# A change to a kernel

A Trainium2 kernel in raw Bass. Each change is traced through the code before it is run; then its result is given, and at the end why.

## The inputs

From the reference program:

~~~python
D_MODEL = 2048
BATCH = 1
SEQ = 256
DEPTH = 1
MIX_WIDTH = D_MODEL
RWKV_WIDTH = MIX_WIDTH // 2
RWKV_HEAD_DIM = 64
RWKV_HEADS = RWKV_WIDTH // RWKV_HEAD_DIM
DECAY_LORA = max(32, int(round(1.8 * RWKV_WIDTH ** 0.5 / 32)) * 32)
AAA_LORA = max(32, int(round(1.8 * RWKV_WIDTH ** 0.5 / 32)) * 32)
GATE_LORA = max(32, int(round(0.6 * RWKV_WIDTH ** 0.8 / 32)) * 32)
RWKV_COLS = 3 * RWKV_WIDTH + DECAY_LORA + AAA_LORA + GATE_LORA
DIFF_WIDTH = MIX_WIDTH - RWKV_WIDTH
DIFF_HEAD_DIM = 64
DIFF_V_DIM = 2 * DIFF_HEAD_DIM
DIFF_HEADS = DIFF_WIDTH // DIFF_V_DIM
DIFF_COLS = 3 * DIFF_WIDTH
IN_COLS = RWKV_COLS + DIFF_COLS
D_FF = 4 * D_MODEL
ROPE_THETA = 10000.0
Q_BLOCK = 128
LN_EPS = 1e-5
RWKV_GN_EPS = 64e-5
SUBLN_EPS = 1e-5
DEEPNORM_ALPHA = (2 * DEPTH) ** 0.25
DEEPNORM_BETA = (8 * DEPTH) ** -0.25
kernel_name = "hymba_rwkv7_diffattn_deepnorm"
~~~

The reference program's inputs, by name, type and shape:

~~~text
x: float32 [1, 256, 2048]
positions: int32 [1, 256]
w_in: float32 [1, 2048, 6432]
mu_shift: float32 [1, 3360]
rwkv_w0: float32 [1, 1024]
rwkv_w_up: float32 [1, 64, 1024]
rwkv_a0: float32 [1, 1024]
rwkv_a_up: float32 [1, 64, 1024]
rwkv_g_up: float32 [1, 160, 1024]
rwkv_k_k: float32 [1, 1024]
rwkv_k_a: float32 [1, 1024]
rwkv_r_k: float32 [1, 16, 64]
rwkv_gn_gain: float32 [1, 1024]
rwkv_gn_bias: float32 [1, 1024]
diff_lambda_q1: float32 [1, 64]
diff_lambda_k1: float32 [1, 64]
diff_lambda_q2: float32 [1, 64]
diff_lambda_k2: float32 [1, 64]
diff_subln_gain: float32 [1, 128]
w_out: float32 [1, 2048, 2048]
ln1_gain: float32 [1, 2048]
ln1_bias: float32 [1, 2048]
w_ff1: float32 [1, 2048, 8192]
w_ff2: float32 [1, 8192, 2048]
ln2_gain: float32 [1, 2048]
ln2_bias: float32 [1, 2048]
~~~

## The kernel

This version passes the check below. Parts that the changes do not touch are left out, as marked.

~~~python
import math
from contextlib import ExitStack
import numpy as np
import concourse.bass as bass
from concourse import mybir
ALU = mybir.AluOpType
ACT = mybir.ActivationFunctionType
F32 = mybir.dt.float32
F32R = mybir.dt.float32r
I32 = mybir.dt.int32
AX_X = mybir.AxisListType.X
P = 128
D = 2048
S = 256
TT_ = S // P
DFF = 4 * D
RW = D // 2
HD = 64
NB = RW // P
DH = 8
KT = D // P
C = 64
NC = S // C
LORA_W, LORA_A, LORA_G = 64, 64, 160
RCOLS = 3 * RW + LORA_W + LORA_A + LORA_G
# ... lines 26 to 31 left out
SLAB = 2048
G_LORA, N_LORA = 0, 3
G_MIX = G_LORA + N_LORA
N_QK = 8
N_MIX = 3 * RW // 256 + N_QK
PER = 5
G_VD = G_MIX + 2 * N_MIX
G_OUT = G_VD + 8
G_FF1 = G_OUT + KT
N_FF1 = DFF // 256
G_FF2 = G_FF1 + 2 * N_FF1
G_END = G_FF2 + DFF // P
NST, NHL = 4, 2
# ... lines 45 to 49 left out
C_SU, C_IU, C_ID, C_BD = 0, P, 2 * P, 3 * P
C_CSU, C_CIU, C_CID = 4 * P, 4 * P + C, 4 * P + 2 * C
C_SMALL = 4 * P + 3 * C
# ... lines 53 to 58 left out
def shape_constants():
    p, q = np.arange(P)[:, None], np.arange(P)[None, :]
    same = p // C == q // C
    out = np.zeros((P, C_ALL), np.float32)
    out[:, C_SU:C_SU + P] = same & (p < q)
    out[:, C_IU:C_IU + P] = same & (p <= q)
    out[:, C_ID:C_ID + P] = p == q
    out[:, C_BD:C_BD + P] = same
    r, e = p % C, np.arange(C)[None, :]
    out[:, C_CSU:C_CSU + C] = r < e
    out[:, C_CIU:C_CIU + C] = r <= e
    out[:, C_CID:C_CID + C] = r == e
    for n in range(6):
        m = 1 << n
        lower = (r // (2 * m) == e // (2 * m)) & (r // m % 2 == 1) & (e // m % 2 == 0)
        upper = (r // (2 * m) == e // (2 * m)) & (r // m % 2 == 0) & (e // m % 2 == 1)
        out[:, C_LEV + n * C:C_LEV + (n + 1) * C] = lower if n == 0 else lower | (r == e)
        if n == 0:
            out[:, C_LEV + 6 * C:C_LEV + 7 * C] = upper
    causal = np.where(q > p, NEG, 0.0)
    out[:, C_ATT:C_ATT + P] = causal
    out[:, C_ATT + 2 * P:C_ATT + 3 * P] = causal
    out[:C, C_SUMW + 14] = 1.0
    out[C:, C_SUMW + 15] = 1.0
    out[:, C_SUMW + 30 + 7] = 1.0
    for b in range(NB):
        at = C_SEL + b * P
        out[2 * b, at:at + C] = 1.0
        out[2 * b + 1, at + C:at + P] = 1.0
        out[b, at + NB * P:at + NB * P + P] = 1.0
    return out
def build(nc, t):
    ctx = ExitStack()
    with ctx:
        BASE, SL_BYTES = 16512, 8192
        SMALL = BASE + 25 * SL_BYTES
        def at(name, slot, shape, dtype=F32, byte=0):
            return nc.alloc_sbuf_tensor_at(name, shape, dtype, offset=BASE + slot * SL_BYTES + byte)
        def small(name, col, shape, dtype=F32):
            return nc.alloc_sbuf_tensor_at(name, shape, dtype, offset=SMALL + 4 * col)
        def sem(name):
            return ctx.enter_context(nc.semaphore(name))
        stage = [at(f"stage{i}", i, [P, SLAB]) for i in range(NST)]
        whi = [at(f"whi{i}", 4 + i, [P, SLAB], F32R) for i in range(NHL)]
        wlo = [at(f"wlo{i}", 6 + i, [P, SLAB], F32R) for i in range(NHL)]
        acthi = at("acthi", 8, [P, KT, S], F32R)
        actlo = at("actlo", 10, [P, KT, S], F32R)
# ... lines 106 to 124 left out
        yt = at("yt", 12, [P, KT, S])
# ... lines 126 to 148 left out
        gm = [at("gm0", 20, [P, NB, P]), at("gm1", 20, [P, NB, P], byte=4096), at("gm2", 11, [P, NB, P], byte=4096)]
# ... lines 150 to 152 left out
        ginv = at("ginv", 21, [2 * NB, S], byte=4096)
        sumg = at("sumg", 21, [P, 32], byte=5120)
        yf = at("yf", 20, [P, NB, S])
# ... lines 156 to 173 stand in the diff
        sums = small("sums", 1960, [P, 2, 4])
        coef = small("coef", 1968, [P, 2, 4])
        lam = small("lam", 1976, [P, 4])
        stats = [small("stats0", 1984, [P, 4, 6]), small("stats1", 1944, [P, 4, 6])]
        moments = [small("moments0", 2008, [P, 4]), small("moments1", 1968, [P, 4])]
        ps = ctx.enter_context(nc.psum_tensor("ps", [P, 8, 512], F32))
        s_stage = [sem(f"stage_loaded{i}") for i in range(NST)]
        s_hi, s_lo, s_used = sem("hi_ready"), sem("lo_ready"), sem("slab_used")
        s_free, s_mix = sem("acc_free"), sem("mix_scaled")
        s_x = [sem(f"x_loaded{i}") for i in range(4)]
        s_xhi, s_xlo = sem("act_hi_ready"), sem("act_lo_ready")
        s_cst, s_pos, s_attc, s_levc, s_gup = (
            sem("consts_loaded"), sem("positions_loaded"), sem("attention_consts_loaded"),
# ... lines 187 to 193 stand in the diff
        s_ang, s_sin, s_tab = sem("angle_step"), sem("sines_ready"), sem("rotary_tables_ready")
        s_rotc, s_rotm, s_rotd = sem("rot_copied"), sem("rot_multiplied"), sem("rotary_done")
        s_sq, s_ss, s_nrm = sem("kk_squares"), sem("kk_sums"), sem("kk_norms")
# ... lines 197 to 219 left out
            sem("norm_windows_loaded"), sem("sum_windows_loaded"), sem("head_rows_loaded"), sem("norm_rows_loaded"), sem("out_sums_read"),
            sem("heads_spread"), sem("gn_inverses"), sem("gn_spread"))
        s_mean, s_cen, s_gsq, s_var, s_sd, s_gn, s_gate, s_yg = (
# ... lines 223 to 233 stand in the diff
            return vec[:, v + n:v + n + 1]
        def vcol(v, blk):
            return vec[:, bass.ds(blk + v, 1)]
        def over(ap, n):
            return ap.unsqueeze(1).broadcast_to([ap.shape[0], n, ap.shape[1]])
        def f(ap):
            return ap.bitcast(F32)
        SU, IU, ID = cst[:, C_SU:C_SU + P], cst[:, C_IU:C_IU + P], cst[:, C_ID:C_ID + P]
# ... lines 242 to 254 left out
        READ = 6
# ... lines 256 to 259 left out
        def head_at(n, part):
            h, r = divmod(n - part, HEAD_STEPS)
            return h if r == 0 and 0 <= h < DH else None
        def updates(n):
            return sum(lev not in (0, READ) for lev, _ in STEPS[:n + 1])
# ... lines 265 to 274 stand in the diff
        def _(sp):
            def slab(n, k, src):
                if not (isinstance(n, int) and n < NST):
                    sp.wait_ge(s_lo, n - (NST - 1))
                sp.dma_start(stage[k % NST][:, :], src).then_inc(s_stage[k % NST], 16)
            def slabs(base, first, last, src):
                with sp.Fori(first, last) as i:
                    for k in range(4):
                        slab(i * 4 + (base + k), base + k, src[bass.ds(i * 4 + k, 1), :, :])
            def x_piece(j):
                sp.dma_start(xstage[:, 4 * j:4 * j + 4, :], t["xT"][:, 4 * j:4 * j + 4, :]).then_inc(s_x[j], 16)
            x_piece(0)
            slab(0, 0, t["w_in"][0])
            for j in range(1, 4):
# ... lines 289 to 294 stand in the diff
            sp.dma_start(cst[:, :], t["consts"][:, 0:C_SMALL]).then_inc(s_cst, 16)
            slab(3, 3, t["w_in"][3])
            sp.dma_start(posi[:, :], t["positions"].partition_broadcast(P)).then_inc(s_pos, 16)
            slabs(4, 0, (G_OUT - 4) // 4, t["w_in"][4:, :, :])
            for g in range(G_OUT // 4 * 4, G_OUT):
                slab(g, g, t["w_in"][g])
            sp.wait_ge(s_lo, G_OUT)
            sp.dma_start(amask[:, :], t["consts"][:, C_ATT:C_ATT + 3 * P]).then_inc(s_attc, 16)
            for j in range(4):
                sp.dma_start(lamv[:, j, :], t["lam"][j:j + 1, :].partition_broadcast(P)).then_inc(s_attc, 16)
# ... lines 305 to 308 left out
            sp.dma_start(sumw[:, :], t["consts"][:, C_SUMW:C_SUMW + 48]).then_inc(s_sumw, 16)
            sp.wait_ge(s_kb, 2)
            sp.dma_start(sel16[:, :, :], t["consts"][0:2 * NB, C_SEL:C_SEL + NB * P]
                         .rearrange("p (h q) -> p h q", q=P)).then_inc(s_sel16, 16)
            sp.dma_start(sumg[:, :], t["consts"][:, C_SUMW:C_SUMW + 32]).then_inc(s_sumg, 16)
            sp.wait_ge(s_sp, 2 * (NC - 1))
            sp.dma_start(gup[:, :, :], t["g_up"]).then_inc(s_gup, 16)
            sp.wait_ge(s_ydn, 4)
            for g in range(G_OUT, G_OUT + 4):
# ... lines 318 to 335 stand in the diff
            def mm(out, lhsT, rhs, start=True, stop=True):
                return pe.matmul(out, lhsT, rhs, start=start, stop=stop, skip_group_check=True)
            def halves_ready(g):
                pe.wait_ge(s_hi, g + 1)
                pe.wait_ge(s_lo, g + 1)
            def chunk(b0, g, k0, width=256, slabs=2, ready=None):
                kts = SLAB // width
                for s in range(slabs):
                    w = (k0 + s) % NHL
                    halves_ready(g + s)
                    for j in range(kts):
                        k = s * kts + j
                        if ready and k % 4 == 0:
                            pe.wait_ge(ready[0], ready[1] + k // 4)
                        for fb in range(width // P):
                            acc = ps[:, b0 + fb, 0:S]
                            cols = slice(j * width + fb * P, j * width + fb * P + P)
                            mm(acc, whi[w][:, cols], acthi[:, k, :], start=(k == 0), stop=False)
# ... lines 354 to 374 stand in the diff
            chunk(2, 2, 2, width=128, slabs=1)
            pe.wait_ge(s_cst, 16)
# ... lines 377 to 379 left out
            for a in range(TT_):
                for q in range(2):
                    mm(ps[:, 4 + 2 * a + q, :], wt[:, tok(a)], wup[:, 512 * q:512 * q + 512]).then_inc(s_z, 1)
            for n in range(2 * NB):
# ... lines 384 to 388 left out
                if n < NB:
                    mm(ps[:, bk, 0:S], aup[64:128, P * b:P * b + P], wa[64:128, :]).then_inc(s_item, 1)
# ... lines 391 to 395 left out
            with pe.Fori(0, NB // 4) as i:
                for jj in range(2):
                    for c in range(PER):
                        m, k0 = PER * jj + c, G_MIX + 2 * (PER * jj + c)
# ... lines 400 to 407 left out
            for m in range(2):
                pe.wait_ge(s_free, 2 + N_MIX - 1 + m)
                for s in range(4):
# ... lines 411 to 413 left out
                    for j in range(4):
                        k = 4 * s + j
                        for a in range(TT_):
                            acc = ps[:, 2 * m + a, :]
                            cols = slice(512 * j, 512 * j + 512)
# ... lines 419 to 528 left out
            for n in range(12):
                src = [lambda b: krv[:, 2 * NB + b, :], lambda b: bt[:, b, :], lambda b: ki[:, b, :]][n // 4]
# ... lines 531 to 654 left out
            gate(3)
            pe.wait_ge(s_sel16, 16)
# ... lines 657 to 704 stand in the diff
                return act.activation(out, in_, func, **kw)
            def hi(g, k0):
                act.wait_ge(s_stage[k0 % NST], (g - k0) * 4 + 16 * (k0 // NST + 1))
                if not (isinstance(g, int) and g < 2):
                    act.wait_ge(s_used, g - 1)
# ... lines 710 to 716 stand in the diff
            x_hi(0)
            hi(0, 0)
            for j in range(1, 4):
                x_hi(j)
            hi(1, 1)
            hi(2, 2)
            act.wait_ge(s_vec, 1)
            act.wait_ge(s_used, 2)
            A(wa[:, :], ps[:, 0, 0:S], ACT.Copy, scale=col(V_OMMU, 24))
            A(sg[0][:, :], ps[:, 1, 0:S], ACT.Copy, scale=col(V_OMMU, 25)).then_inc(s_mix, 1)
# ... lines 727 to 729 left out
            act.wait_ge(s_used, 3)
            A(sg[1][:, :], ps[:, 2, 0:S], ACT.Copy, scale=col(V_OMMU, 26)).then_inc(s_mix, 1)
# ... lines 732 to 737 left out
            for n in range(2 * NB):
                b, bk = n % NB, 4 + n % 4
                act.wait_ge(s_item, n + 1)
                if n < NB:
                    A(bt[:, b, :], ps[:, bk, 0:S], ACT.Sigmoid, bias=col(V_A0, b)).then_inc(s_itemd, 1)
# ... lines 743 to 751 left out
            with act.Fori(0, NB // 4) as i:
                for jj in range(2):
                    for c in range(PER):
                        m, k0 = PER * jj + c, G_MIX + 2 * (PER * jj + c)
                        p0 = 2 * (m % 2)
                        hi(i * (4 * PER) + (k0 + 2), k0 + 2)
                        if c == 1:
                            act.wait_ge(s_free, i * (2 * PER) + (PER * jj + 3))
                            for fb in range(2):
                                b = i * 4 + (2 * jj + fb)
                                last = A(sqt[:, fb, :], krv[:, bass.ds(b, 1), :].squeeze(1), ACT.Square,
                                         scale=vcol(V_KK, b))
# ... lines 764 to 769 left out
                        if c < 3:
                            for fb in range(2):
                                blk = i * 4 + (NB * c + 2 * jj + fb)
                                last = A(krv[:, bass.ds(blk, 1), :].squeeze(1), ps[:, p0 + fb, 0:S], ACT.Copy,
                                         scale=vcol(V_OMMU, blk))
# ... lines 775 to 794 left out
            def probs(h):
# ... lines 796 to 798 left out
                for c in range(2):
                    for a in range(TT_):
                        o = (0, P)[a]
                        last = A(pr[:, c, o:o + P * (a + 1)], sm[:, c, o:o + P * (a + 1)], ACT.Exp,
                                 scale=HD ** -0.5, bias=nmx[:, 0, 2 * c + a:2 * c + a + 1],
# ... lines 804 to 841 left out
            for g in range(4):
                if g % 2 == 0:
                    act.wait_ge(s_z1p, g // 2 + 1)
                A(z1[:, 2 * g:2 * g + 2, :, :].rearrange("p b a q -> p (b a q)"), ps[:, 4 * (g // 2) + 2 + g % 2, :],
                  ACT.Copy).then_inc(s_z1, 1)
            for c in range(NC):
                a, cb = c // 2, C * (c % 2)
                for G in range(2):
                    act.wait_ge(s_u, 2 * c + G + 1)
                    A(um[cb:cb + C, 4 * G:4 * G + 4, a, :],
                      ps[cb:cb + C, 3 * G + 1, :].rearrange("p (b q) -> p b q", b=4), ACT.Copy).then_inc(s_uc, 1)
            def copied(g):
                act.wait_ge(s_y, 2 * (g // 2) + 2)
                A(yf[:, 2 * g:2 * g + 2, :].rearrange("p b (a c q) -> p c (b a) q", a=TT_, c=2),
                  banks(4 + 2 * (g // 2), 2, 256 * (g % 2), 256 * (g % 2) + 256).rearrange("p c (u q) -> p c u q", q=C),
                  ACT.Copy).then_inc(s_yc, 1)
# ... lines 858 to 867 left out
            hi(G_OUT, G_OUT)
            squared(3)
            act.wait_ge(s_var, 1)
# ... lines 871 to 903 stand in the diff
                if not last:
                    hi(i * 4 + (k0 + 3), k0 + 3)
                act.wait_ge(s_used, i * 4 + (k0 + 2))
                A(hid[:, bass.ds(i * 4 + 2 * k, 2), :], ps[:, 2 * k:2 * k + 2, 0:S], ACT.Relu).then_inc(s_relu, 1)
            with act.Fori(0, N_FF1 // 2 - 1) as i:
# ... lines 909 to 929 stand in the diff
            def lo(g, k0):
                dve.wait_ge(s_hi, g + 1)
                if not (isinstance(g, int) and g < 2):
                    dve.wait_ge(s_used, g - 1)
                TTn(wlo[k0 % NHL][:, :], stage[k0 % NST][:, :], f(whi[k0 % NHL][:, :]), ALU.subtract
                    ).then_inc(s_lo, 1)
            def mix(out, acc, mu):
                return STT(out[:, 1:S], acc[:, 0:S - 1], mu, out[:, 1:S], ALU.mult, ALU.add)
            def x_lo(j):
                dve.wait_ge(s_xhi, j + 1)
                TTn(actlo[:, 4 * j:4 * j + 4, :], xstage[:, 4 * j:4 * j + 4, :], f(acthi[:, 4 * j:4 * j + 4, :]),
                    ALU.subtract).then_inc(s_xlo, 1)
# ... lines 942 to 947 left out
            dve.wait_ge(s_vecl, 16)
            TS(vec[:, V_OMMU:V_OMMU + 27], vec[:, V_MU:V_MU + 27], -1.0, 1.0, ALU.mult, ALU.add)
            TS(vec[:, V_OMKA:V_OMKA + 8], vec[:, V_KA:V_KA + 8], -1.0, 1.0, ALU.mult, ALU.add)
            TS(vec[:, V_G08:V_G08 + 1], vec[:, V_SG:V_SG + 1], 1.0 - LAMBDA_INIT, None, ALU.mult).then_inc(s_vec, 1)
# ... lines 952 to 986 left out
            with dve.Fori(0, NB // 4) as i:
                for jj in range(2):
                    def pair(x, o=0):
# ... lines 990 to 993 left out
                    for c in range(PER):
                        m, k0 = PER * jj + c, G_MIX + 2 * (PER * jj + c)
# ... lines 996 to 1138 left out
            for c in range(NC):
# ... lines 1140 to 1149 left out
                for G in range(2):
# ... lines 1151 to 1155 left out
                    else:
                        TTn(st[c + 1][:, bs, :], pp, st[c][:, bs, :], ALU.add).then_inc(s_stm, 1)
                        dve.wait_ge(s_stm, 2 * (c - 1) + G + 1)
                        TTn(st[c + 1][:, bs, :], st[c + 1][:, bs, :], gm[c][:, bs, :], ALU.mult).then_inc(s_st, 1)
            def centred(g):
                y512 = yf[:, 2 * g:2 * g + 2, :].rearrange("p b q -> p (b q)")
                dve.wait_ge(s_mean, g + 1)
                STT(y512, ps[:, g, :], -1.0 / HD, y512, ALU.mult, ALU.add).then_inc(s_cen, 1)
            def finished(g):
                bl = slice(2 * g, 2 * g + 2)
                dve.wait_ge(s_bc, g + 1)
                TTn(yf[:, bl, :], yf[:, bl, :], ps[:, g, :].rearrange("p (b q) -> p b q", b=2), ALU.mult).then_inc(s_gn, 1)
# ... lines 1168 to 1177 left out
                last.then_inc(s_yg, 1)
            for g in range(4):
                centred(g)
            dve.wait_ge(s_sd, 1)
            dve.reciprocal(ginv[:, :], ginv[:, :]).then_inc(s_ginv, 1)
            def split(src, n, h, used):
# ... lines 1184 to 1203 stand in the diff
                chain += 1
# ... lines 1205 to 1249 stand in the diff
                if not last:
                    lo(i * 4 + (k0 + 3), k0 + 3)
                dve.wait_ge(s_relu, i * 2 + (k + 1))
                h2 = hid[:, bass.ds(i * 4 + 2 * k, 2), :]
                TTn(h2, ps[:, 2 * k:2 * k + 2, 0:S], h2, ALU.mult).then_inc(s_ff, 1)
            with dve.Fori(0, N_FF1 // 2 - 1) as i:
# ... lines 1256 to 1274 stand in the diff
            with pool.Fori(0, NB // 2) as j:
                def pair(x):
                    return x[:, bass.ds(j * 2, 2), :]
                kk, bb, kb_, e = pair(krv), pair(bt), pair(ki), pair(e2)
                kt = kr[:, bass.ds(j * 2, 2), :, 0, :]
                pool.wait_ge(s_kk, j + 1)
                PT(bb, bb, kk, ALU.mult).then_inc(s_pl, 1)
                PT(kt, kt, kk.rearrange("p b (a q) -> p b a q", a=TT_), ALU.mult).then_inc(s_pl, 1)
                pool.wait_ge(s_pl, j * 4 + 2)
                PT(bb, bb, e, ALU.mult).then_inc(s_pl, 1)
                PT(kb_, kb_, e, ALU.mult).then_inc(s_pl, 1)
# ... lines 1286 to 1292 left out
            for c in range(3):
# ... lines 1294 to 1297 left out
                PT(gm[c][:, :, :], over(BD, NB), gam[:, :, c:c + 1].broadcast_to([P, NB, P]), ALU.mult
                   ).then_inc(s_gm, 1)
            pool.wait_ge(s_hi, G_OUT + 1)
# ... lines 1301 to 1320 stand in the diff
    w_in = a["w_in"][0]
    def cut(w, c0, width, slabs):
        piece = w[:, c0:c0 + width].reshape(slabs, KT // slabs, P, width)
        return piece.transpose(0, 2, 1, 3).reshape(slabs, P, -1)
    slabs = [cut(w_in, 3 * RW, 256, 2), cut(w_in, RCOLS - P, P, 1)]
    for j in range(RW // 256):
# ... lines 1327 to 1329 left out
    ff1 = np.concatenate([cut(a["w_ff1"][0], 256 * j, 256, 2) for j in range(N_FF1)])
    def blocks(v):
        return np.asarray(v).reshape(-1, P).T
    mu = a["mu_shift"][0]
    inv_freq = np.float32(10000.0) ** (-np.arange(0, HD, 2, dtype=np.float32) / np.float32(HD))
    vecs = np.concatenate([
        blocks(mu[RW:2 * RW]), blocks(mu[0:RW]), blocks(mu[2 * RW:3 * RW]),
        blocks(mu[3 * RW:3 * RW + 2 * P]), blocks(mu[RCOLS - P:RCOLS]),
        blocks(a["rwkv_k_k"][0]), blocks(a["rwkv_k_a"][0]), blocks(a["rwkv_r_k"][0].reshape(-1)),
        blocks(a["rwkv_a0"][0]), blocks(a["rwkv_gn_gain"][0]), blocks(a["rwkv_gn_bias"][0]),
        a["diff_subln_gain"][0].reshape(P, 1),
        np.tile(inv_freq, 4).reshape(P, 1).astype(np.float32),
# ... lines 1342 to 1347 stand in the diff
    gup[P - (LORA_G - P):, 1, :] = g_up[P:LORA_G]
    x = a["x"][0]
# ... lines 1350 to 1357 stand in the diff
    }
    return {k: np.ascontiguousarray(v) for k, v in out.items()}
# ... lines 1360 to 1370 left out
~~~

## The check

Each version is built for the chip and then run in the instruction-level simulator with its race detector on. The run must end, and the outputs must be finite and agree with the reference within bounds. A version can fail by a data race, a semaphore race, a deadlock, NaN or inf, wrong values, a read of memory that it has not written, or a refusal by the build. The simulator fills memory that was never written with NaN and refuses most reads of bytes that still belong to an earlier tile.

## Change 1, to the kernel above

~~~diff
--- before.py
+++ after.py
@@ -156,18 +156,20 @@
         gup = at("gup", 10, [P, 2, RW])
         gsq = at("gsq", 24, [P, NB, S])
         xres = at("xres", 22, [P, TT_, D])
-        gain1 = at("gain1", 14, [P, D])
-        bias1 = at("bias1", 15, [P, D])
+        x1f = at("x1f", 14, [P, KT, S])
+        gain1 = at("gain1", 12, [P, D])
+        bias1 = at("bias1", 13, [P, D])
         hid = at("hid", 14, [P, DFF // P, S])
-        gain2 = at("gain2", 12, [P, D])
-        bias2 = at("bias2", 13, [P, D])
+        gain2 = at("gain2", 8, [P, D])
+        bias2 = at("bias2", 9, [P, D])
         cst = small("cst", 0, [P, C_SMALL])
+        lncol = small("lncol", C_SMALL, [P, 2, KT])
         vec = small("vec", 768, [P, V_ALL])
         wt = small("wt", 888, [65, S])
         wa = small("wa", 888 + 256, [P, S])
         sg = [small(f"sg{i}", 888 + 512 + 256 * i, [P, S]) for i in range(2)]
-        shi = [small(f"shi{i}", 888 + 256 * i, [P, S], F32R) for i in range(2)]
-        slo = [small(f"slo{i}", 888 + 512 + 256 * i, [P, S], F32R) for i in range(2)]
+        shi = [at(f"shi{i}", 24, [P, 2, S], F32R, byte=2048 * i) for i in range(2)]
+        slo = [at(f"slo{i}", 24, [P, 2, S], F32R, byte=4096 + 2048 * i) for i in range(2)]
         gam = small("gam", 1912, [P, NB, NC])
         mx = small("mx", 1944, [P, 2, 4])
         nmx = small("nmx", 1952, [P, 2, 4])
@@ -187,7 +189,7 @@
             sem("level_masks_loaded"), sem("gate_up_loaded"))
         s_ln1c, s_ln2c, s_xres, s_out = (
             sem("ln1_vectors_loaded"), sem("ln2_vectors_loaded"), sem("x_reloaded"), sem("output_stored"))
-        s_vecl = sem("vectors_loaded")
+        s_vecl, s_lncol = sem("vectors_loaded"), sem("ln1_columns_loaded")
         s_vec, s_lup = sem("vectors_ready"), sem("lora_weights_loaded")
         s_lora, s_z, s_sig = sem("lora_activated"), sem("decay_logits"), sem("decay_sigmoid")
         s_item, s_itemd, s_gam = sem("rate_or_cumsum"), sem("rate_or_cumsum_done"), sem("chunk_decay_kept")
@@ -223,11 +225,11 @@
             sem("gn_means"), sem("gn_centred"), sem("gn_squares"), sem("gn_vars"), sem("gn_roots"),
             sem("gn_step"), sem("gate_ready"), sem("rwkv_out_ready"))
         s_ahi, s_alo = sem("moving_hi_ready"), sem("moving_lo_ready")
-        s_row, s_ln, s_std, s_rs, s_nrmq, s_gq, s_lnd, s_lnp, s_lnk = (
-            sem("row_sums_ready"), sem("ln_moments"), sem("ln_roots"), sem("ln_scales"), sem("ln_normalised"),
+        s_row, s_ln, s_std, s_rs, s_nrmq, s_nrmd, s_gq, s_lnd, s_lnp, s_lnk = (
+            sem("row_sums_ready"), sem("ln_moments"), sem("ln_roots"), sem("ln_scales"), sem("ln_normalised"), sem("ln_normalised_vector"),
             sem("ln_gained"), sem("ln_done_vector"), sem("ln_done_pool"), sem("ln_chain"))
         s_pg = sem("ln_gained_pool")
-        s_xt, s_x1h, s_x1l = sem("x1_transposed"), sem("x1_hi"), sem("x1_lo")
+        s_xt, s_x1h, s_x1f, s_x1l = sem("x1_transposed"), sem("x1_hi"), sem("x1_scaled"), sem("x1_lo")
         s_relu, s_ff = sem("relu_ready"), sem("hidden_ready")
         block = ctx.enter_context(nc.Block())
         def col(v, n=0):
@@ -265,10 +267,14 @@
         def level_before(n):
             lev, s = STEPS[n]
             return STEPS.index((lev - 1, s))
-        def ln_done(eng, n, a, q):
-            eng.wait_ge((s_lnp, s_lnd)[a], 4 * n + q + 1)
+        HALF = D // 2
+        BY_POOL, BY_VECTOR = ((0, 0), (0, 1), (1, 0)), ((0, 2), (0, 3), (1, 1), (1, 2), (1, 3))
+        def xt_bank(pair):
+            return (2, 3, 4, 5, 6, 7, 2, 3)[pair]
         def hr(hp):
             return slice(HD * hp, HD * hp + HD)
+        def quarter(q):
+            return slice(512 * q, 512 * q + 512)
         def tok(a):
             return slice(P * a, P * a + P)
         @block.sync
@@ -289,6 +295,7 @@
                 x_piece(j)
             slab(1, 1, t["w_in"][1])
             sp.dma_start(vec[:, 0:V_IN], t["vecs"]).then_inc(s_vecl, 16)
+            sp.dma_start(lncol[:, :, :], t["ln1_cols"]).then_inc(s_lncol, 16)
             slab(2, 2, t["w_in"][2])
             sp.dma_start(wup[:, :], t["w_up"]).then_inc(s_lup, 16)
             sp.dma_start(aup[64:128, :], t["a_up"]).then_inc(s_lup, 16)
@@ -318,18 +325,23 @@
                 slab(g, g, t["w_out"][g - G_OUT])
             sp.wait_ge(s_y, 4)
             sp.dma_start(xres[:, :, :], t["x"].rearrange("(a p) d -> p a d", p=P)).then_inc(s_xres, 16)
+            slabs(G_OUT + 4, 0, KT // 4 - 1, t["w_out"][4:, :, :])
+            slabs(G_FF1, 0, 1, t["w_ff1"])
+            sp.wait_ge(s_alo, KT)
             sp.dma_start(gain1[:, :], t["ln1_gain"].partition_broadcast(P)).then_inc(s_ln1c, 16)
             sp.dma_start(bias1[:, :], t["ln1_bias"].partition_broadcast(P)).then_inc(s_ln1c, 16)
-            slabs(G_OUT + 4, 0, KT // 4 - 1, t["w_out"][4:, :, :])
-            slabs(G_FF1, 0, N_FF1 // 2, t["w_ff1"])
+            slabs(G_FF1, 1, N_FF1 // 2, t["w_ff1"])
+            slabs(G_FF2, 0, 2, t["w_ff2"])
+            sp.wait_ge(s_used, G_FF2)
             sp.dma_start(gain2[:, :], t["ln2_gain"].partition_broadcast(P)).then_inc(s_ln2c, 16)
             sp.dma_start(bias2[:, :], t["ln2_bias"].partition_broadcast(P)).then_inc(s_ln2c, 16)
-            slabs(G_FF2, 0, DFF // P // 4, t["w_ff2"])
-            for a in range(TT_):
-                for q in range(4):
-                    ln_done(sp, 1, a, q)
-                    cols = slice(512 * q, 512 * q + 512)
-                    sp.dma_start(t["out"][tok(a), cols], xres[:, a, cols]).then_inc(s_out, 16)
+            slabs(G_FF2, 2, DFF // P // 4, t["w_ff2"])
+            for a, q in ((0, 0), (0, 2), (0, 1), (0, 3), (1, 1), (1, 0), (1, 2), (1, 3)):
+                if (a, q) in BY_POOL:
+                    sp.wait_ge(s_lnp, 8 + BY_POOL.index((a, q)) + 1)
+                else:
+                    sp.wait_ge(s_lnd, BY_VECTOR.index((a, q)) + 1)
+                sp.dma_start(t["out"][tok(a), quarter(q)], xres[:, a, quarter(q)]).then_inc(s_out, 16)
             sp.wait_ge(s_out, 16 * 4 * TT_)
         @block.tensor
         def _(pe):
@@ -354,21 +366,21 @@
                             mm(acc, whi[w][:, cols], actlo[:, k, :], start=False, stop=False)
                             last = mm(acc, wlo[w][:, cols], acthi[:, k, :], start=False, stop=(k == KT - 1))
                     last.then_inc(s_used, 1)
-            def rows(g, k0, n, first, last_, each=False):
-                w, h = k0 % NHL, n % 2
+            def rows(g, k0, n, h, first, last_, each=False):
+                w, b = k0 % NHL, n % 2
                 halves_ready(g)
-                outs = [(a, q) for a in range(TT_) for q in range(4)]
-                if isinstance(g, int) and g == G_OUT:
-                    outs = [(a, q) for q in range(4) for a in range(TT_)]
-                for a, q in outs:
-                    if isinstance(g, int) and g == G_OUT:
+                order = [(a, q, kk) for kk in range(2) for q in range(2) for a in range(TT_)]
+                if each:
+                    order = [(a, q, kk) for a in range(TT_) for q in range(2) for kk in range(2)]
+                for a, q, kk in order:
+                    if isinstance(g, int) and g == G_OUT and kk == 0 and a == 0:
                         pe.wait_ge(s_yg, q + 1)
-                    acc = ps[:, 4 * a + q, :]
-                    cols = slice(512 * q, 512 * q + 512)
-                    mm(acc, shi[h][:, tok(a)], whi[w][:, cols], start=first, stop=False)
-                    mm(acc, slo[h][:, tok(a)], whi[w][:, cols], start=False, stop=False)
-                    last = mm(acc, shi[h][:, tok(a)], wlo[w][:, cols], start=False, stop=last_)
-                    if each and (a, q) != (TT_ - 1, 3):
+                    acc = ps[:, 4 * a + 2 * h + q, :]
+                    cols = slice(HALF * kk + 512 * q, HALF * kk + 512 * q + 512)
+                    mm(acc, shi[b][:, kk, tok(a)], whi[w][:, cols], start=(first and kk == 0), stop=False)
+                    mm(acc, slo[b][:, kk, tok(a)], whi[w][:, cols], start=False, stop=False)
+                    last = mm(acc, shi[b][:, kk, tok(a)], wlo[w][:, cols], start=False, stop=(last_ and kk == 1))
+                    if each and kk == 1 and (a, q) != (TT_ - 1, 1):
                         last.then_inc(s_row, 1)
                 last.then_inc(s_used, 1)
             chunk(0, 0, 0, ready=(s_xlo, 1))
@@ -657,48 +669,64 @@
             pe.wait_ge(s_ginv, 1)
             for g in range(4):
                 spread(g)
-            for n in range(4):
+            for n in range(KT):
                 pe.wait_ge(s_ahi, n + 1)
                 pe.wait_ge(s_alo, n + 1)
-                rows(G_OUT + n, G_OUT + n, n, n == 0, False)
-            with pe.Fori(1, KT // 4 - 1) as i:
-                for k in range(4):
-                    pe.wait_ge(s_ahi, i * 4 + (k + 1))
-                    pe.wait_ge(s_alo, i * 4 + (k + 1))
-                    rows(i * 4 + (G_OUT + k), G_OUT + k, k, False, False)
-            for n in range(KT - 4, KT):
-                pe.wait_ge(s_ahi, n + 1)
-                pe.wait_ge(s_alo, n + 1)
-                rows(G_OUT + n, G_OUT + n, n, False, n == KT - 1, each=(n == KT - 1))
-            for n in range(8):
-                a, j = n // 4, n % 4
-                ln_done(pe, 0, a, j)
-                for q in range(4):
-                    k = 4 * j + q
-                    last = pe.transpose(ps[:, n, P * q:P * q + P], xres[:, a, P * k:P * k + P], ID)
-                last.then_inc(s_xt, 1)
-            pe.wait_ge(s_x1h, 4)
-            chunk(0, G_FF1, G_FF1, ready=(s_x1l, 5))
+                h, kp = divmod(n, KT // 2)
+                if kp == 0 and h:
+                    pe.wait_ge(s_yg, 4)
+                rows(G_OUT + n, G_OUT + n, n, h, kp == 0, kp == KT // 2 - 1, each=(kp == KT // 2 - 1))
+            def turn(a, pair):
+                pe.wait_ge((s_nrmq, s_nrmd)[a], pair // 2 + 1)
+                for kk in range(2):
+                    o, k = S * kk + P * a, 2 * pair + kk
+                    last = pe.transpose(ps[:, xt_bank(pair), o:o + P], xres[:, a, P * k:P * k + P], ID)
+                if a:
+                    last.then_inc(s_xt, 1)
+            for pair in range(4):
+                turn(0, pair)
+            for pair in range(4):
+                turn(1, pair)
+            for s in range(2):
+                w = (G_FF1 + s) % NHL
+                halves_ready(G_FF1 + s)
+                for j in range(8):
+                    k = 8 * s + j
+                    if k == 4 or k == 8:
+                        for a in range(TT_):
+                            turn(a, k // 2 + 2)
+                            turn(a, k // 2 + 3)
+                    pe.wait_ge(s_x1l, k + 1)
+                    for fb in range(2):
+                        acc = ps[:, fb, 0:S]
+                        cols = slice(256 * j + fb * P, 256 * j + fb * P + P)
+                        mm(acc, whi[w][:, cols], acthi[:, k, :], start=(k == 0), stop=False)
+                        mm(acc, whi[w][:, cols], actlo[:, k, :], start=False, stop=False)
+                        last = mm(acc, wlo[w][:, cols], acthi[:, k, :], start=False, stop=(k == KT - 1))
+                last.then_inc(s_used, 1)
             chunk(2, G_FF1 + 2, G_FF1 + 2)
             with pe.Fori(1, N_FF1 // 2) as i:
                 for k in range(2):
                     pe.wait_ge(s_ff, i * 2 + (k - 1))
                     chunk(2 * k, i * 4 + (G_FF1 + 2 * k), G_FF1 + 2 * k)
-            pe.wait_ge(s_ff, N_FF1)
-            NF = DFF // P
-            for n in range(4):
-                pe.wait_ge(s_ahi, KT + n + 1)
-                pe.wait_ge(s_alo, KT + n + 1)
-                rows(G_FF2 + n, G_FF2 + n, n, n == 0, False)
-            with pe.Fori(1, NF // 4 - 1) as i:
-                for k in range(4):
-                    pe.wait_ge(s_ahi, i * 4 + (KT + k + 1))
-                    pe.wait_ge(s_alo, i * 4 + (KT + k + 1))
-                    rows(i * 4 + (G_FF2 + k), G_FF2 + k, k, False, False)
-            for n in range(NF - 4, NF):
-                pe.wait_ge(s_ahi, KT + n + 1)
-                pe.wait_ge(s_alo, KT + n + 1)
-                rows(G_FF2 + n, G_FF2 + n, n, False, n == NF - 1, each=(n == NF - 1))
+            NG = DFF // P // 4
+            for h in range(2):
+                pe.wait_ge(s_ff, N_FF1 - 1 + h)
+                g0 = h * NG // 2
+                for n in range(4 * g0, 4 * g0 + 4):
+                    pe.wait_ge(s_ahi, KT + n + 1)
+                    pe.wait_ge(s_alo, KT + n + 1)
+                    rows(G_FF2 + n, G_FF2 + n, n, h, n == 4 * g0, False)
+                with pe.Fori(g0 + 1, g0 + NG // 2 - 1) as i:
+                    for k in range(4):
+                        pe.wait_ge(s_ahi, i * 4 + (KT + k + 1))
+                        pe.wait_ge(s_alo, i * 4 + (KT + k + 1))
+                        rows(i * 4 + (G_FF2 + k), G_FF2 + k, k, h, False, False)
+                g1 = g0 + NG // 2 - 1
+                for n in range(4 * g1, 4 * g1 + 4):
+                    pe.wait_ge(s_ahi, KT + n + 1)
+                    pe.wait_ge(s_alo, KT + n + 1)
+                    rows(G_FF2 + n, G_FF2 + n, n, h, False, n == 4 * g1 + 3, each=(n == 4 * g1 + 3))
         @block.scalar
         def _(act):
             def A(out, in_, func, **kw):
@@ -710,7 +738,7 @@
                 A(whi[k0 % NHL][:, :], stage[k0 % NST][:, :], ACT.Copy).then_inc(s_hi, 1)
             def split(src, g, n, h):
                 act.wait_ge(s_used, g - 1)
-                A(shi[h][:, :], src, ACT.Copy).then_inc(s_ahi, 1)
+                A(shi[h][:, :, :], src, ACT.Copy).then_inc(s_ahi, 1)
             def x_hi(j):
                 act.wait_ge(s_x[j], 16)
                 A(acthi[:, 4 * j:4 * j + 4, :], xstage[:, 4 * j:4 * j + 4, :], ACT.Copy).then_inc(s_xhi, 1)
@@ -871,33 +899,33 @@
             A(ginv[:, :], ps[0:2 * NB, 0, 0:S], ACT.Sqrt, scale=1.0 / HD, bias=vec[0:2 * NB, V_GNEPS:V_GNEPS + 1]
               ).then_inc(s_sd, 1)
             act.wait_ge(s_ydn, 4)
-            A(shi[0][:, :], yt[:, 0, :], ACT.Copy).then_inc(s_ahi, 1)
-            with act.Fori(0, KT // 4 - 1) as i:
-                for k in range(4):
-                    hi(i * 4 + (G_OUT + k + 1), G_OUT + k + 1)
-                    split(yt[:, bass.ds(i * 4 + (k + 1), 1), :].squeeze(1), i * 4 + (G_OUT + k + 1), None, (k + 1) % 2)
-            for k in range(KT - 4, KT - 1):
-                hi(G_OUT + k + 1, G_OUT + k + 1)
-                split(yt[:, k + 1, :], G_OUT + k + 1, None, (k + 1) % 2)
+            A(shi[0][:, :, :], yt[:, 0:2, :], ACT.Copy).then_inc(s_ahi, 1)
+            for n in range(1, KT):
+                kp = n % (KT // 2)
+                hi(G_OUT + n, G_OUT + n)
+                if n >= 4 and n < 8:
+                    act.wait_ge(s_yg, kp - 3)
+                split(yt[:, 2 * kp:2 * kp + 2, :], G_OUT + n, None, n % 2)
             def root(n, a):
                 act.wait_ge(s_ln, TT_ * n + a + 1)
                 A(moments[a][:, 2:3], moments[a][:, 1:2], ACT.Sqrt, bias=col(V_LNEPS)).then_inc(s_std, 1)
-            def normalise(n, a):
-                act.wait_ge(s_rs, TT_ * n + a + 1)
-                for q in range(4):
-                    x = xres[:, a, 512 * q:512 * q + 512]
-                    A(x, x, ACT.Identity, scale=moments[a][:, 2:3], bias=moments[a][:, 3:4]).then_inc(s_nrmq, 1)
+            def normalise(a, q):
+                x = xres[:, a, quarter(q)]
+                A(x, x, ACT.Identity, scale=moments[a][:, 2:3], bias=moments[a][:, 3:4]).then_inc(s_nrmq, 1)
             hi(G_FF1, G_FF1)
             root(0, 0)
+            act.wait_ge(s_rs, 1)
             normalise(0, 0)
+            normalise(0, 1)
             root(0, 1)
-            normalise(0, 1)
-            for n in range(8):
-                act.wait_ge(s_xt, n + 1)
-                a, j = n // 4, n % 4
-                A(acthi[:, 4 * j:4 * j + 4, tok(a)], ps[:, n, :].rearrange("p (k q) -> p k q", k=4), ACT.Copy
-                  ).then_inc(s_x1h, 1)
+            normalise(0, 2)
+            normalise(0, 3)
             hi(G_FF1 + 1, G_FF1 + 1)
+            act.wait_ge(s_lncol, 16)
+            for k in range(KT):
+                act.wait_ge(s_xt, k // 2 + 1)
+                A(acthi[:, k, :], ps[:, xt_bank(k // 2), S * (k % 2):S * (k % 2) + S], ACT.Identity,
+                  scale=lncol[:, 0, k:k + 1], bias=lncol[:, 1, k:k + 1]).then_inc(s_x1h, 1)
             def ff1(i, k, last=False):
                 k0 = G_FF1 + 2 * k
                 hi(i * 4 + (k0 + 2), k0 + 2)
@@ -909,21 +937,28 @@
                 for k in range(2):
                     ff1(i, k)
             for k in range(2):
+                if k == 1:
+                    act.wait_ge(s_ff, 1)
+                    A(shi[0][:, :, :], hid[:, 0:2, :], ACT.Copy).then_inc(s_ahi, 1)
                 ff1(N_FF1 // 2 - 1, k, k == 1)
-            act.wait_ge(s_ff, 1)
-            A(shi[0][:, :], hid[:, 0, :], ACT.Copy).then_inc(s_ahi, 1)
-            NF = DFF // P
+            NG = DFF // P // 4
+            for n in range(1, 4):
+                hi(G_FF2 + n, G_FF2 + n)
+                act.wait_ge(s_ff, n + 1)
+                split(hid[:, 2 * n:2 * n + 2, :], G_FF2 + n, None, n % 2)
             act.wait_ge(s_ff, N_FF1)
-            with act.Fori(0, NF // 4 - 1) as i:
-                for k in range(4):
-                    hi(i * 4 + (G_FF2 + k + 1), G_FF2 + k + 1)
-                    split(hid[:, bass.ds(i * 4 + (k + 1), 1), :].squeeze(1), i * 4 + (G_FF2 + k + 1), None, (k + 1) % 2)
-            for k in range(NF - 4, NF - 1):
-                hi(G_FF2 + k + 1, G_FF2 + k + 1)
-                split(hid[:, k + 1, :], G_FF2 + k + 1, None, (k + 1) % 2)
-            for a in range(TT_):
-                root(1, a)
-                normalise(1, a)
+            for h in range(2):
+                with act.Fori((1, NG // 2)[h], (NG // 2, NG)[h]) as i:
+                    for k in range(4):
+                        hi(i * 4 + (G_FF2 + k), G_FF2 + k)
+                        split(hid[:, bass.ds(i * 8 + (2 * k - h * DFF // P), 2), :], i * 4 + (G_FF2 + k), None, k % 2)
+            root(1, 0)
+            act.wait_ge(s_rs, 3)
+            normalise(0, 0)
+            root(1, 1)
+            normalise(0, 1)
+            act.wait_ge(s_rs, 4)
+            normalise(1, 0)
         @block.vector
         def _(dve):
             TTn, TS, STT = dve.tensor_tensor, dve.tensor_scalar, dve.scalar_tensor_tensor
@@ -1184,20 +1219,12 @@
                 dve.wait_ge(s_ahi, n + 1)
                 if used is not None:
                     dve.wait_ge(s_used, used)
-                TTn(slo[h][:, :], src, f(shi[h][:, :]), ALU.subtract).then_inc(s_alo, 1)
+                TTn(slo[h][:, :, :], src, f(shi[h][:, :, :]), ALU.subtract).then_inc(s_alo, 1)
             dve.wait_ge(s_gate, 4)
-            split(yt[:, 0, :], 0, 0, None)
+            split(yt[:, 0:2, :], 0, 0, None)
             for g in range(4):
                 finished(g)
             dve.wait_ge(s_lo, G_OUT + 1)
-            with dve.Fori(0, KT // 4 - 1) as i:
-                for k in range(4):
-                    lo(i * 4 + (G_OUT + k + 1), G_OUT + k + 1)
-                    split(yt[:, bass.ds(i * 4 + (k + 1), 1), :].squeeze(1), i * 4 + (k + 1), (k + 1) % 2,
-                          i * 4 + (G_OUT + k))
-            for k in range(KT - 4, KT - 1):
-                lo(G_OUT + k + 1, G_OUT + k + 1)
-                split(yt[:, k + 1, :], k + 1, (k + 1) % 2, G_OUT + k)
             chain = 0
             def link(ins):
                 nonlocal chain
@@ -1205,45 +1232,60 @@
                 ins.then_inc(s_lnk, 1)
                 dve.wait_ge(s_lnk, chain)
             def add_and_measure(n, a, q):
-                if (a, q) == (TT_ - 1, 3):
-                    dve.wait_ge(s_used, (G_FF1, G_END)[n])
+                h, i = q // 2, 2 * a + q % 2
+                if i == 3:
+                    dve.wait_ge(s_used, ((G_OUT + KT // 2, G_FF1), (G_FF2 + DFF // P // 2, G_END))[n][h])
                 else:
-                    dve.wait_ge(s_row, 7 * n + 4 * a + q + 1)
-                x = xres[:, a, 512 * q:512 * q + 512]
+                    dve.wait_ge(s_row, 6 * n + 3 * h + i + 1)
+                x = xres[:, a, quarter(q)]
                 link(STT(x, x, ALPHA, ps[:, 4 * a + q, :], ALU.mult, ALU.add))
-                return dve.bn_stats(stats[a][:, q, :], x)
-            def scales(n, a, last):
+                last = dve.bn_stats(stats[a][:, q, :], x)
+                if q == 3:
+                    link(last)
+                    dve.bn_aggr(moments[a][:, 0:2], stats[a][:, :, :]).then_inc(s_ln, 1)
+            def scales(n, a):
                 m = moments[a]
-                link(last)
-                dve.bn_aggr(m[:, 0:2], stats[a][:, :, :]).then_inc(s_ln, 1)
                 dve.wait_ge(s_std, TT_ * n + a + 1)
                 link(dve.reciprocal(m[:, 2:3], m[:, 2:3]))
                 STT(m[:, 3:4], m[:, 0:1], -1.0, m[:, 2:3], ALU.mult, ALU.mult).then_inc(s_rs, 1)
-            def gained(n, q, gain, bias):
-                x, cols = xres[:, 1, 512 * q:512 * q + 512], slice(512 * q, 512 * q + 512)
-                dve.wait_ge(s_nrmq, 8 * n + 4 + q + 1)
-                TTn(x, x, gain[:, cols], ALU.mult).then_inc(s_gq, 1)
-                dve.wait_ge(s_gq, 4 * n + q + 1)
-                TTn(x, x, bias[:, cols], ALU.add).then_inc(s_lnd, 1)
-            def layer_norm(n, gain, bias):
-                for a in range(TT_):
-                    for q in range(4):
-                        last = add_and_measure(n, a, q)
-                    scales(n, a, last)
-                for q in range(4):
-                    gained(n, q, gain, bias)
-            def x1_low(n):
-                dve.wait_ge(s_x1h, n + 1)
-                a, j = n // 4, n % 4
-                TTn(actlo[:, 4 * j:4 * j + 4, tok(a)], ps[:, n, :].rearrange("p (k q) -> p k q", k=4),
-                    f(acthi[:, 4 * j:4 * j + 4, tok(a)]), ALU.subtract).then_inc(s_x1l, 1)
-            dve.wait_ge(s_xres, 16)
-            dve.wait_ge(s_ln1c, 32)
-            layer_norm(0, gain1, bias1)
-            for n in range(8):
-                x1_low(n)
+            def last_sweep(n):
+                add_and_measure(n, 0, 2)
+                add_and_measure(n, 0, 3)
+                add_and_measure(n, 1, 2)
+                scales(n, 0)
+                add_and_measure(n, 1, 3)
+            FIRST_SWEEP = ((0, 0), (0, 1), (1, 0), (1, 1))
+            for n in range(1, KT):
+                kp = n % (KT // 2)
+                lo(G_OUT + n, G_OUT + n)
+                split(yt[:, 2 * kp:2 * kp + 2, :], n, n % 2, G_OUT + n - 1)
+                if n == 9:
+                    dve.wait_ge(s_xres, 16)
+                if 9 <= n < 13:
+                    add_and_measure(0, *FIRST_SWEEP[n - 9])
+            last_sweep(0)
+            scales(0, 1)
+            dve.wait_ge(s_rs, 2)
+            def normalise(q):
+                x = xres[:, 1, quarter(q)]
+                TS(x, x, moments[1][:, 2:3], moments[1][:, 3:4], ALU.mult, ALU.add).then_inc(s_nrmd, 1)
+            def scaled(k):
+                dve.wait_ge(s_xt, k // 2 + 1)
+                TS(x1f[:, k, :], ps[:, xt_bank(k // 2), S * (k % 2):S * (k % 2) + S], lncol[:, 0, k:k + 1],
+                   lncol[:, 1, k:k + 1], ALU.mult, ALU.add).then_inc(s_x1f, 1)
+            dve.wait_ge(s_lncol, 16)
+            normalise(0)
+            normalise(1)
+            for k in range(4):
+                scaled(k)
+            normalise(2)
+            for k in range(4, 8):
+                scaled(k)
             dve.wait_ge(s_lo, G_FF1 + 1)
             lo(G_FF1 + 1, G_FF1 + 1)
+            normalise(3)
+            for k in range(8, KT):
+                scaled(k)
             def ff1(i, k, last=False):
                 k0 = G_FF1 + 2 * k
                 lo(i * 4 + (k0 + 2), k0 + 2)
@@ -1256,19 +1298,41 @@
                 for k in range(2):
                     ff1(i, k)
             for k in range(2):
+                if k == 1:
+                    split(hid[:, 0:2, :], KT, 0, None)
                 ff1(N_FF1 // 2 - 1, k, k == 1)
-            NF = DFF // P
-            split(hid[:, 0, :], KT, 0, None)
-            with dve.Fori(0, NF // 4 - 1) as i:
+            NG = DFF // P // 4
+            for n in range(1, 4):
+                lo(G_FF2 + n, G_FF2 + n)
+                split(hid[:, 2 * n:2 * n + 2, :], KT + n, n % 2, G_FF2 + n - 1)
+            with dve.Fori(1, NG // 2) as i:
                 for k in range(4):
-                    lo(i * 4 + (G_FF2 + k + 1), G_FF2 + k + 1)
-                    split(hid[:, bass.ds(i * 4 + (k + 1), 1), :].squeeze(1), i * 4 + (KT + k + 1), (k + 1) % 2,
-                          i * 4 + (G_FF2 + k))
-            for k in range(NF - 4, NF - 1):
-                lo(G_FF2 + k + 1, G_FF2 + k + 1)
-                split(hid[:, k + 1, :], KT + k + 1, (k + 1) % 2, G_FF2 + k)
+                    lo(i * 4 + (G_FF2 + k), G_FF2 + k)
+                    split(hid[:, bass.ds(i * 8 + 2 * k, 2), :], i * 4 + (KT + k), k % 2, i * 4 + (G_FF2 + k - 1))
+            for n in range(2 * NG, 2 * NG + 8):
+                lo(G_FF2 + n, G_FF2 + n)
+                split(hid[:, 2 * n - 4 * NG:2 * n - 4 * NG + 2, :], KT + n, n % 2, G_FF2 + n - 1)
+                if n == 2 * NG + 1:
+                    dve.wait_ge(s_lnp, 8)
+                if 1 <= n - 2 * NG < 5:
+                    add_and_measure(1, *FIRST_SWEEP[n - 2 * NG - 1])
+            with dve.Fori(NG // 2 + 2, NG) as i:
+                for k in range(4):
+                    lo(i * 4 + (G_FF2 + k), G_FF2 + k)
+                    split(hid[:, bass.ds(i * 8 + (2 * k - DFF // P), 2), :], i * 4 + (KT + k), k % 2,
+                          i * 4 + (G_FF2 + k - 1))
+            last_sweep(1)
             dve.wait_ge(s_ln2c, 32)
-            layer_norm(1, gain2, bias2)
+            dve.wait_ge(s_rs, 3)
+            for n, (a, q) in enumerate(BY_VECTOR):
+                if n == 1:
+                    scales(1, 1)
+                if n == 2:
+                    dve.wait_ge(s_rs, 4)
+                x, m = xres[:, a, quarter(q)], moments[a]
+                STT(x, x, m[:, 0:1], gain2[:, quarter(q)], ALU.subtract, ALU.mult).then_inc(s_gq, 1)
+                dve.wait_ge(s_gq, n + 1)
+                STT(x, x, m[:, 2:3], bias2[:, quarter(q)], ALU.mult, ALU.add).then_inc(s_lnd, 1)
         @block.gpsimd
         def _(pool):
             PT = pool.tensor_tensor
@@ -1301,20 +1365,27 @@
             PT(wlo[G_OUT % NHL][:, :], stage[G_OUT % NST][:, :], f(whi[G_OUT % NHL][:, :]), ALU.subtract
                ).then_inc(s_lo, 1)
             pool.wait_ge(s_hi, G_FF1 + 1)
-            pool.wait_ge(s_stage[(G_FF1 + 3) % NST], 16 * ((G_FF1 + 3) // NST + 1))
+            pool.wait_ge(s_lo, G_FF1)
             PT(wlo[G_FF1 % NHL][:, :], stage[G_FF1 % NST][:, :], f(whi[G_FF1 % NHL][:, :]), ALU.subtract
                ).then_inc(s_lo, 1)
-            def gained(n, gain, bias):
+            for k in range(KT):
+                pool.wait_ge(s_x1h, k + 1)
+                pool.wait_ge(s_x1f, k + 1)
+                PT(actlo[:, k, :], x1f[:, k, :], f(acthi[:, k, :]), ALU.subtract).then_inc(s_x1l, 1)
+            def gained(n, a, q, gain, bias):
+                x = xres[:, a, quarter(q)]
+                PT(x, x, gain[:, quarter(q)], ALU.mult).then_inc(s_pg, 1)
+                pool.wait_ge(s_pg, n)
+                PT(x, x, bias[:, quarter(q)], ALU.add).then_inc(s_lnp, 1)
+            pool.wait_ge(s_xt, KT // 2)
+            pool.wait_ge(s_ln1c, 32)
+            for a in range(TT_):
                 for q in range(4):
-                    x, cols = xres[:, 0, 512 * q:512 * q + 512], slice(512 * q, 512 * q + 512)
-                    pool.wait_ge(s_nrmq, 8 * n + q + 1)
-                    PT(x, x, gain[:, cols], ALU.mult).then_inc(s_pg, 1)
-                    pool.wait_ge(s_pg, 4 * n + q + 1)
-                    PT(x, x, bias[:, cols], ALU.add).then_inc(s_lnp, 1)
-            pool.wait_ge(s_ln1c, 32)
-            gained(0, gain1, bias1)
+                    gained(4 * a + q + 1, a, q, gain1, bias1)
             pool.wait_ge(s_ln2c, 32)
-            gained(1, gain2, bias2)
+            for n, (a, q) in enumerate(BY_POOL):
+                pool.wait_ge(s_nrmq, 4 + n + 1)
+                gained(8 + n + 1, a, q, gain2, bias2)
 OUT_SHAPE = (1, S, D)
 def layout(inputs):
     a = {k: np.asarray(v) for k, v in inputs.items()}
@@ -1342,6 +1413,9 @@
         np.tile(np.repeat(np.array([-1.0, 1.0], np.float32), 32), 2).reshape(P, 1),
         np.full((P, 1), GN_EPS, np.float32), np.full((P, 1), SUB_EPS, np.float32),
         np.full((P, 1), LN_EPS, np.float32)], axis=1)
+    def sweeps(w):
+        return w.reshape(-1, 2, P, 2, D // 2).transpose(3, 0, 2, 1, 4).reshape(-1, P, D)
+    ln1_cols = np.stack([blocks(a["ln1_gain"].reshape(-1)), blocks(a["ln1_bias"].reshape(-1))], axis=1)
     g_up = a["rwkv_g_up"][0]
     gup = np.zeros((P, 2, RW), np.float32)
     gup[:, 0, :] = g_up[0:P]
@@ -1350,8 +1424,8 @@
     out = {
         "x": x, "xT": x.T.reshape(KT, P, S).transpose(1, 0, 2),
         "positions": a["positions"].astype(np.int32).reshape(1, S),
-        "w_in": np.concatenate(slabs), "w_out": np.roll(a["w_out"][0].reshape(KT, P, D), DH, axis=0), "w_ff1": ff1,
-        "w_ff2": a["w_ff2"][0].reshape(DFF // P, P, D), "vecs": vecs, "consts": shape_constants(),
+        "w_in": np.concatenate(slabs), "w_out": sweeps(np.roll(a["w_out"][0], RW, axis=0)), "w_ff1": ff1,
+        "w_ff2": sweeps(a["w_ff2"][0]), "vecs": vecs, "ln1_cols": ln1_cols, "consts": shape_constants(),
         "w_up": np.concatenate([a["rwkv_w_up"][0], a["rwkv_w0"]]), "a_up": a["rwkv_a_up"][0], "g_up": gup,
         "lam": np.concatenate([a["diff_lambda_q1"], a["diff_lambda_k1"], a["diff_lambda_q2"], a["diff_lambda_k2"]]),
         "ln1_gain": a["ln1_gain"], "ln1_bias": a["ln1_bias"], "ln2_gain": a["ln2_gain"], "ln2_bias": a["ln2_bias"],
~~~

### Trace

1. Hunks in order.
- Buffers: `x1f` at slots 14-15; `gain1`/`bias1` to 12/13 (over `yt`); `gain2`/`bias2` to 8/9 (over `acthi`); `lncol` new; `shi`/`slo` to slot 24 (over `gsq`), shape `[P, 2, S]`.
- Semaphores `s_lncol`, `s_nrmd`, `s_x1f`.
- Helpers `xt_bank`, `quarter`, `BY_POOL`, `BY_VECTOR`.
- SP: `lncol` load; gain loads behind `s_alo`, `s_used`; new store order.
- PE: `rows` in half sweeps `h`; `turn`; first FF1 chunk inlined; FF2 in two sweeps.
- ACT: pair splits; `acthi` from banks 2-7 with scale and bias; new LN order.
- DVE: `add_and_measure` interleaved; `normalise`, `scaled`; LN2 tail.
- Pool: new wait for `wlo`; `actlo`; `gained`.
- Layout: `sweeps`, `ln1_cols`.

2. Constants. KT = 16, N_MIX = 20, G_VD = 43, G_OUT = 51, G_FF1 = 67, N_FF1 = 32, G_FF2 = 131, G_END = 195, NG = 16.

3. Space. `C_SMALL` = 512 + 192 = 704, and `lncol` takes 32 columns, 704-735, below `vec` at 768. `shi` covers bytes 0-4095 of slot 24, `slo` 4096-8191. `x1f` is 16 KiB over slots 14-15. Its first write follows `s_xt`, after all out-projection rows.

4. `shi[0]` over `gsq`. ACT writes it after `act.wait_ge(s_var, 1)` and `s_ydn`. The PE lines that read `gsq` are left out.

5. Gain loads. `sp.wait_ge(s_alo, KT)`: the 16th DVE split follows the 16th ACT split, the last reads of `yt`. That split needs `s_used >= 66`, so slabs to 65, already issued. `slabs(G_FF1, 0, 1)` ends at slab 70 with `s_lo >= 67`, which is DVE's `lo(66)`: no cycle. `gain2` over `acthi` waits `s_used >= 131`, the end of FF1. Slab 138 before it waits `s_lo >= 135`, supplied by `lo(134)`. `dve.wait_ge(s_ln2c, 32)` guards the read.

6. Pool `wlo[67 % 2]`. It overwrites what PE read for slab 65, so it needs `s_used >= 66`. `pool.wait_ge(s_hi, 68)` is ACT's `hi(67, 67)`, which waited `s_used >= g - 1` = 66. `s_lo >= 67` puts its increment after `lo(66)`.

7. `rows` counts. With `each`, (0,0), (0,1), (1,0) increment `s_row` and (1,1) increments `s_used`. That gives 3 per sweep, matching `6 * n + 3 * h + i + 1`. For `i == 3`, h = 0 waits 59, the count after slab 58. Sweep 0 writes banks 0, 1, 4, 5; sweep 1 writes 2, 3, 6, 7, while DVE reads the first set at n = 9..12. The banks are disjoint, and each group starts once with `first and kk == 0`.

8. `s_yg`. Slab 51 waits `s_yg >= q + 1` before banks `q` and `4 + q`. Sweep 1 waits 4. ACT's split n = 4..7 waits `kp - 3` = 1..4. DVE runs `finished(0..3)` after its split 0, so these are met.

9. `turn`. For a = 0, `s_nrmq >= pair // 2 + 1` follows `s_rs >= 1`, from `scales(0, 0)` after reads of banks 2, 3 and 6. Pairs 0-3 write banks 2, 3, 4, 5, all read by then. Pairs 4 and 5 (banks 6, 7) come at k = 4, after `turn(1, ·)` waited `s_nrmd`, which follows `add_and_measure(0, 1, 3)`. Pairs 6 and 7 reuse banks 2, 3 at k = 8, after `s_x1l >= 8`, which implies both readers finished k = 0..7. `chunk(2, …)` follows `s_x1l >= 16`.

10. Deadlock in that region? DVE: `normalise(0)`, `normalise(1)`, `scaled(0..3)` need `s_xt` 1, 2, given by `turn(1, 0)`, `turn(1, 1)`, which need only `s_nrmd >= 1`. `normalise(2)` precedes `scaled(4..7)`. `turn(1, 6)` needs `s_nrmd >= 4`; `normalise(3)` sits behind `lo(68)`, needing `s_hi >= 69` and `s_used >= 67`. ACT's `hi(68)` precedes its k loop and waits 67, met after slab 66. `s_used` reaches 68 after s = 0 without `lo(68)`. No cycle forms.

11. Who reads the transposed banks? ACT: `act.wait_ge(s_xt, k // 2 + 1)`, then `A(acthi[:, k, :], ps[:, xt_bank(k // 2), …])`. DVE: `dve.wait_ge(s_xt, k // 2 + 1)`, then `TS(x1f[:, k, :], ps[:, xt_bank(k // 2), …])`. For k = 0 both read `ps[:, 2, 0:256]`, all 128 partitions, released by the same increment. For k = 1 both read `ps[:, 2, 256:512]`.

12. Does any wait order the two? ACT's loop waits only `s_lncol` and `s_xt`. DVE's path waits `s_rs`, `s_lncol`, `s_xt`. `s_x1h` and `s_x1f` are waited on only by Pool. The removed `x1_low` carried `dve.wait_ge(s_x1h, n + 1)` before DVE read bank n, and that wait left with it. DVE reaches `scaled(0)` just after `normalise(1)`, and ACT has by then issued its own normalises and `hi(68)`, so both can be released by `s_xt = 1` together. The Trainium skill, "PSUM — Partial Sum Buffer", states that two engines on one bank and quadrant at once raise a collision error, ScalarE read against VectorE read included, whatever the columns. The reads of banks 2-7 for k = 0..15 are unordered: a PSUM bank conflict.

13. Pool `gained` on `xres`. `s_xt >= 8` covers every transpose read and, through `turn`, every normalise. DVE's LN2 update waits `s_lnp >= 8`.

14. FF2. Sweep 0 writes banks 0, 1, 4, 5 after `s_ff >= 31` (chunk 30, banks 0-1). Chunk 31 holds banks 2-3, and sweep 1 waits 32. ACT indices: h = 1, i = 8, k = 0 gives 64 − 64 = 0; i = 15, k = 3 gives 62. DVE n = 32 gives 64 − 64 = 0, and its loop starts at i = 10, slab 171, after n = 39. `s_row` for n = 1 runs 7-12.

15. LN2 tail. `s_nrmq` is 4 after LN1; ACT adds (0,0), (0,1), (1,0), matching `BY_POOL` waits 5-7. DVE takes the other five quarters with `(x − mean) · gain · rstd + bias`. `root(1, 1)` needs `s_ln >= 4` from `last_sweep(1)`; `scales(1, 1)` gives `s_rs = 4`. Stores wait `s_lnp` 9-11 and `s_lnd` 1-5.

16. Layout. `sweeps` orders slabs by column half, then k-pair, each row as (kk, 1024 columns), matching `HALF * kk + 512 * q`. Rolling by `RW` rows equals the old roll by 8 blocks.

17. Weighing. Counts, indices and overwrites close on quoted lines, with no cycle. The missing order of steps 11-12 holds on every schedule, first on bank 2 at k = 0, after LN1. Whether the detector flags two reads of one bank is the open point; the Trainium skill does not say. The forecast is a PSUM bank conflict between ACT's `acthi` read and DVE's `scaled`.

Verdict before the run: it fails with a data race (chance of passing: 30 in 100).

### Result

The version failed with a data race.

~~~text
PsumBankConflict: PSUM bank conflict (core 0): Activation READ(ps) and the earlier DVE READ(ps) both use PSUM bank 2, partitions 0-31, and nothing orders them: the earlier instruction is DVE instruction #447 and engine Activation is only synchronized with DVE instructions through #444.
Prior Instruction I-7793 : DVE TensorScalarPtr wait:S[x1_transposed]>=1 out=[dt.float32@x1f_118_set+256:[[4096, 128], [1, 256]]] in=[dt.float32@ps_set+1280:[[4096, 128], [1, 256]], dt.float32@lncol_125_set+1:[[32, 128], [1, 1]], dt.float32@lncol_125_set+17:[[32, 128], [1, 1]]] op0=AluOpType.mult reverse0=False op1=AluOpType.add reverse1=False apply_transpose=False is_tensor_scalar_addr=False is_scalar_tensor_tensor=False is_tensor_tensor_scan=False negate_second_output=False  update:S[x1_scaled]++1
Current Instruction I-6355 : ACT Activation wait:S[x1_transposed]>=1 out=[dt.float32r@acthi_57_set:[[4096, 128], [1, 256]]] in=[dt.float32@ps_set+1024:[[4096, 128], [1, 256]], dt.float32@lncol_125_set+16:[[32, 128], [1, 1]], dt.float32@lncol_125_set:[[32, 128], [1, 1]], 0] func=ActivationFunctionType.Identity  update:S[x1_hi]++1
~~~

## Trying a fix

Steps 11 and 12 found it: DVE #447, offset 1280 and `lncol` column 1, is `scaled(1)`; the Activation read at 1024 is k = 0. Both use bank 2, so `scaled(k)` must wait for ACT's whole pair, not merely `s_x1h >= k + 1`.

~~~diff
--- before.py
+++ after.py
@@ -1272,4 +1272,5 @@
             def scaled(k):
                 dve.wait_ge(s_xt, k // 2 + 1)
+                dve.wait_ge(s_x1h, k // 2 * 2 + 2)
                 TS(x1f[:, k, :], ps[:, xt_bank(k // 2), S * (k % 2):S * (k % 2) + S], lncol[:, 0, k:k + 1],
                    lncol[:, 1, k:k + 1], ALU.mult, ALU.add).then_inc(s_x1f, 1)
~~~

`s_x1h` reaches 2, 4, ..., 16 only after ACT's two reads of each bank. Banks 2 and 3 return to ACT through `s_x1f`, `s_x1l >= 8` and a new `s_xt`. ACT's loop waits on no `s_x1f`; pairs 4 and 5 need `normalise(2)`, issued before `scaled(4)`, and pairs 6 and 7 follow `normalise(3)`. No cycle appears. The remaining risk is a later fault in FF2 or the final LayerNorm that this stop hid. Chance of passing: 85 in 100.

The patched version passed the check.

The run confirms that the added wait closes the conflict and that no later fault stops the check; the patched version was not run on a chip. The patch cures the fault: ACT's two reads of each pair now precede DVE's two reads of that pair. It gives up the overlap of those readers within one bank and DVE's freedom to read a pair before ACT; different banks may still be read together. The printed code shows no other place to mend.

## Why change 1 failed

The Trainium skill, "PSUM — Partial Sum Buffer", gives the rule: two engines may not use one bank and quadrant at once, two reads included, whatever the columns. Before the change, `dve.wait_ge(s_x1h, n + 1)` in `x1_low` kept that order. Results on a chip would be at risk too: the same page reports a collision error and mostly wrong data for colliding readers when the reads overlap in time (not run).

The trace in hindsight. Steps 11 and 12 decided it. Step 5 has a wrong count: the 16th split needs `s_used >= 65`, not 66, and so slabs to 64, not 65, since ACT waits `g - 1` with g = 66 and DVE waits `G_OUT + n - 1` with n = 15; its conclusion stands. Step 10 says that `turn(1, 0)` and `turn(1, 1)` need only `s_nrmd >= 1`, which leaves out that PE first runs `turn(0, 0)` to `turn(0, 3)`, and these need `s_nrmq >= 2`; ACT gives that count after `s_rs >= 1`, so still no cycle forms. Step 12's remark that ACT has by then issued all its normalises and `hi(68)` rests on no wait, since on ACT's side the first `s_xt` increment needs only `s_nrmq >= 2` and, through DVE's `scales(0, 1)`, `root(0, 1)`; the missing order does not depend on it. Step 17 overstates that overwrites close on quoted lines, because step 4 had already left one open. The result settles the doubt of step 17: the checker flags two unordered reads of one bank, here on disjoint columns, which step 12 covered with "whatever the columns". Step 4 rested on left-out PE lines and said so. Step 3 timed the first write of `x1f` but did not show what else uses slots 14-15. The printed `hid` does; its first write waits `s_used >= 69`, after PE has waited `s_x1l >= 16`, so Pool has read all of `x1f` by then. Other buffer lines are left out. The patched version keeps the placements of steps 3 and 4 unchanged and passed the check, which closes them for the simulator only.

To carry over. When a change lets two of TensorE, ScalarE and VectorE access one PSUM bank and quadrant, check that waits order the two accesses, directly or through other engines, even when both are reads and their columns are disjoint. A common producer semaphore does not order two readers against each other. List the waits that leave with a removed function, since one of them may have been that order.
